# A change to a kernel

A Trainium2 kernel in Tile for eight cores. Each change is traced through the code before it is run; then its result is given, and at the end why.

## The inputs

From the reference program:

~~~python
D_MODEL = 2048
BATCH = 1
SEQ = 512
DEPTH = 1
CHUNK = 64
N_META = 16
FRONT_PAD = CHUNK - N_META
Q_BLOCK = 128
EPS = 1e-6
RET_WIDTH = D_MODEL // 2
RET_DV = 128
RET_HEADS = RET_WIDTH // RET_DV
RET_DK = 128
RET_QK = RET_HEADS * RET_DK
DIFF_WIDTH = D_MODEL // 2
DIFF_DH = 64
DIFF_DV = 2 * DIFF_DH
DIFF_HEADS = DIFF_WIDTH // DIFF_DV
DIFF_QK = DIFF_HEADS * 2 * DIFF_DH
MIX_WIDTH = RET_WIDTH + DIFF_WIDTH
IN_SIZES = [RET_QK, RET_QK, RET_WIDTH, RET_WIDTH, DIFF_QK, DIFF_QK, DIFF_WIDTH, DIFF_WIDTH]
IN_WIDTH = sum(IN_SIZES)
kernel_name = 'hymba_retention_diffattn_chunk_causal'
_drawn_inputs = setup_float32
def setup_float32(seed: int = 0) -> dict:
    key = jax.random.key(0)
    ks = jax.random.split(key, 13)
    f32 = jnp.float32
    return {
        'x': jax.random.normal(ks[0], (BATCH, SEQ, D_MODEL), f32),
        'meta_tokens': jax.random.normal(ks[1], (N_META, D_MODEL), f32),
        'norm_g': 1.0 + 0.01 * jax.random.normal(ks[2], (DEPTH, D_MODEL), f32),
        'w_in': jax.random.normal(ks[3], (DEPTH, D_MODEL, IN_WIDTH), f32) * D_MODEL ** -0.5,
        'w_out': jax.random.normal(ks[4], (DEPTH, MIX_WIDTH, D_MODEL), f32) * MIX_WIDTH ** -0.5,
        'ret_norm_g': 1.0 + 0.01 * jax.random.normal(ks[5], (DEPTH, RET_WIDTH), f32),
        'diff_norm_g': 1.0 + 0.01 * jax.random.normal(ks[6], (DEPTH, DIFF_WIDTH), f32),
        'lambda_q1': 0.1 * jax.random.normal(ks[7], (DEPTH, DIFF_DH), f32),
        'lambda_k1': 0.1 * jax.random.normal(ks[8], (DEPTH, DIFF_DH), f32),
        'lambda_q2': 0.1 * jax.random.normal(ks[9], (DEPTH, DIFF_DH), f32),
        'lambda_k2': 0.1 * jax.random.normal(ks[10], (DEPTH, DIFF_DH), f32),
        'final_norm_g': 1.0 + 0.01 * jax.random.normal(ks[11], (D_MODEL,), f32),
    }
def setup_float32(seed=0):
    import zlib
    import numpy as np
    out = dict(_drawn_inputs(seed))
    spreads = {}
    factors = {'norm_g': 5.747,
     'ret_norm_g': 55.812,
     'diff_norm_g': 64.0,
     'lambda_q1': 26.864,
     'lambda_k1': 41.952,
     'lambda_q2': 28.925,
     'lambda_k2': 43.862,
     'final_norm_g': 33.7}
    for name, (base, spread) in spreads.items():
        noise = np.random.default_rng([zlib.crc32(name.encode()), seed]).standard_normal(out[name].shape)
        drawn = base * np.exp(spread * noise) if base else spread * noise
        out[name] = __import__('jax').numpy.asarray(drawn.astype(out[name].dtype))
    for name, factor in factors.items():
        out[name] = (out[name] * factor).astype(out[name].dtype)
    return out
def setup_inputs():
    return {k: jnp.asarray(v).astype(jnp.bfloat16) for k, v in setup_float32(0).items()}
~~~

## The kernel

This version passes the check below.

~~~python
import numpy as np
import ml_dtypes
import concourse.bass as bass
from concourse import mybir
from concourse.libnrt import PhysicalAddress, logical_to_physical_core_id
from concourse.replica_groups import get_dma_mask_from_physical
BF = mybir.dt.bfloat16
U16 = mybir.dt.uint16
F32 = mybir.dt.float32
ACT = mybir.ActivationFunctionType
ALU = mybir.AluOpType
AX = mybir.AxisListType
D = 2048
KT = 16
NM = 16
PIECES = ((0, 2), (2, 4), (4, 8), (8, 12), (12, 14), (14, 16))
EPS = 1e-6
LAM_INIT = 0.8 - 0.6 * float(np.exp(-0.3 * 0))
NEG = -1e30
OCLIP = 2.0**66
OVER = 2.0**108
FSC = 2.0**-22
LMAX = 88.7
LAMCLIP = 2.0**115
def input_shard_spec():
    return {
        "x": (None, ("core_a", "core_b", "hbm"), None),
        "w_out": (None, None, ("core_a", "core_b", "hbm")),
        "ret_norm_g": (None, ("core_a", "core_b", "hbm")),
        "diff_norm_g": (None, ("core_a", "core_b", "hbm")),
        "final_norm_g": (("core_a", "core_b", "hbm"),),
    }
def _tables():
    bf = ml_dtypes.bfloat16
    p = np.arange(128)
    tab = np.zeros((8, 128, 1152), np.float32)
    lin = np.zeros((8, 2, 528), np.float32)
    pos = 48 + np.arange(528)
    for h in range(8):
        s8 = 2.0 ** (2 - h)
        t, s = p[:, None], p[None, :]
        c = np.where(s > t, -2.0 * s8 * (s - t), 0.0)
        c = np.where((t < 64) & (s >= 64), NEG, c)
        tab[h, :, :128] = c
        lg = np.log(np.float32(1.0 - 2.0 ** (-5.0 - h)))
        s, tt = p[:, None], np.arange(512)[None, :]
        dec = np.exp(lg * np.abs(tt - s)) * 128.0**-0.5
        dec = np.where((s >= 64) & (tt < 64), 0.0, dec)
        tab[h, :, 128:640] = dec
        tab[h, :NM, 640:] = np.exp(lg * ((64 + np.arange(512))[None, :] - (48 + np.arange(NM))[:, None])) * 128.0**-0.5
        lin[h, 0] = s8 * 64 * (pos // 64)
        lin[h, 1] = s8 * (pos % 64)
    return tab.astype(bf), lin.astype(bf)
def kernel(tc, ins, outs):
    nc = tc.nc
    out = outs[0]
    x, w_in, w_out = ins["x"], ins["w_in"], ins["w_out"]
    tab_np, lin_np = _tables()
    tab_d = nc.inline_tensor(tab_np, name="tab_const")
    lin_d = nc.inline_tensor(lin_np, name="lin_const")
    def after(inst, other, why):
        tc.add_manual_dep(inst.ins, other.ins.name, mybir.DependencyInfo(mybir.DependencyClass.Sync, mybir.DependencyReason.DATA), reason=why)
    with (
        tc.sbuf_pool(name="const", bufs=1) as cp,
        tc.sbuf_pool(name="work", bufs=3) as wk,
        tc.psum_pool(name="ptr", bufs=2) as ptr,
        tc.psum_pool(name="ppp", bufs=3) as ppp,
        tc.psum_pool(name="pat", bufs=3) as pat,
        tc.manual_schedule(),
    ):
        def psT(shape, nm, dt=BF):
            return ptr.tile(shape, dt, name=nm, tag="tr")
        def psP(shape, nm):
            return ppp.tile(shape, F32, name=nm, tag="pp")
        def psA(shape, nm):
            return pat.tile(shape, F32, name=nm, tag="at")
        xl = cp.tile([80, D], BF, name="xl")
        gv = cp.tile([16, 128], BF, name="gv")
        hgain = cp.tile([128, 2], BF, name="hgain")
        ws = {g: cp.tile([128, KT, 128], BF, name=f"w_{g}") for g in ("rq", "rk", "dq", "dk")}
        wv = cp.tile([128, KT, 256], BF, name="wv")
        wg = cp.tile([128, KT, 256], BF, name="wg")
        wo = cp.tile([128, KT, 256], BF, name="wo")
        tab = cp.tile([128, 1024], BF, name="tab")
        tabc = cp.tile([128, 128], BF, name="tabc")
        xa = cp.tile([64, 8, 256], BF, name="xa")
        xs = cp.tile([128, 4, 256], BF, name="xs")
        gfin = cp.tile([128, 256], BF, name="gfin")
        lqk = cp.tile([1, 4, 64], BF, name="lqk")
        qd0 = cp.tile([128, 512], BF, name="qd0")
        qd1 = cp.tile([128, 512], BF, name="qd1")
        kd0 = cp.tile([128, 528], BF, name="kd0")
        kd1 = cp.tile([128, 528], BF, name="kd1")
        xq = [cp.tile([128, k1 - k0, 528], BF, name=f"xq{q}") for q, (k0, k1) in enumerate(PIECES)]
        mineq = [cp.tile([128, k1 - k0, 64], BF, name=f"mineq{q}") for q, (k0, k1) in enumerate(PIECES)]
        rbc = cp.tile([128, 528], F32, name="rbc")
        rcol = cp.tile([128, 5], F32, name="rcol")
        rs2 = cp.tile([128, 1], F32, name="rs2")
        twin = cp.tile([64, 2, 64], F32, name="twin")
        dup = cp.tile([128, 64], BF, name="dup")
        rc8 = cp.tile([128, 8], F32, name="rc8")
        scl = cp.tile([128, 8, 2], F32, name="scl")
        rhl = cp.tile([128, 8], BF, name="rhl")
        dhl = cp.tile([128, 8, 64], BF, name="dhl")
        oneb = cp.tile([128, 128], BF, name="oneb")
        ev = [cp.tile([128, 8, 2, 128], BF, name=f"ev{i}") for i in range(4)]
        mine = [cp.tile([128, 2, 128], BF, name=f"mine{i}") for i in range(4)]
        fin = [cp.tile([128, 8, 260 if i == 3 else 258], U16, name=f"fin{i}") for i in range(4)]
        def wload(dst, sec, k0=0, k1=KT):
            src = w_in[0, k0 * 128:k1 * 128, bass.ds(pid * 128 + sec * 1024, 128)].rearrange("(k p) c -> p k c", p=128)
            return nc.sync.dma_start(out=dst, in_=src)
        nc.scalar.dma_start(out=xl[0:64, :], in_=x[0, :, :])
        nc.scalar.dma_start(out=gv[0:16, :], in_=ins["norm_g"][0, :].rearrange("(k p) -> k p", p=128))
        nc.scalar.dma_start(out=xl[64:80, :], in_=ins["meta_tokens"][:, :])
        idf = cp.tile([128, 128], F32, name="idf")
        idb = cp.tile([128, 128], BF, name="idb")
        onesf = cp.tile([128, 128], F32, name="onesf")
        mhalf = cp.tile([128, 2], F32, name="mhalf")
        vmT = cp.tile([128, 2, 128], BF, name="vmT")
        nc.gpsimd.memset(idf[:], 0.0)
        nc.gpsimd.affine_select(out=idf[:], in_=idf[:], compare_op=ALU.not_equal, fill=1.0, base=0, pattern=[[-1, 128]], channel_multiplier=1)
        groups = [list(range(8))]
        with tc.collective(replica_groups=groups, shared_outs=[t[:] for t in xq + ev + fin + [xa, rc8]], sems=16) as cc:
            here = pid = nc.partition_id()
            wload(ws["dq"][:, 0:8, :], 4, 0, 8)
            wload(ws["dk"][:, 0:4, :], 5, 0, 4)
            for j, nm in enumerate(("lambda_q1", "lambda_k1", "lambda_q2", "lambda_k2")):
                nc.sync.dma_start(out=lqk[:, j, :], in_=ins[nm][:, :])
            nc.scalar.preload_act_table(ACT.Exp)
            nc.vector.tensor_copy(out=idb[:], in_=idf[:])
            nc.vector.memset(mhalf[:], -0.5)
            nc.vector.memset(onesf[:], 1.0)
            nc.vector.memset(oneb[:], 1.0)
            nc.vector.tensor_copy(out=twin[:], in_=idf[0:64, 0:64].unsqueeze(1).to_broadcast([64, 2, 64]))
            nc.vector.tensor_tensor(out=dup[:], in0=idb[:, 0:64], in1=idb[:, 64:128], op=ALU.add)
            nc.vector.memset(kd1[0:64, :], 0.0)
            gT = cp.tile([128, 18], F32, name="gT")
            ssq = cp.tile([80, 1], F32, name="ssq")
            rs = cp.tile([80, 1], F32, name="rs")
            junk = cp.tile([80, D], BF, name="junk")
            nlam = cp.tile([128, 1], F32, name="nlam")
            dgx = cp.tile([80, 17], F32, name="dgx")
            acc = [psP([128, 512], "pj") for _ in range(3)] + [psA([128, 512], "pj")]
            def warm(n):
                for _ in range(n):
                    nc.tensor.matmul(acc[0][:, 0:128], lhsT=idb[:], rhs=idb[:], start=True, stop=True)
            warm(16)
            pg = psT([128, 16], "pg")
            nc.tensor.transpose(pg[:], gv[0:16, :], idb[0:16, 0:16])
            nc.vector.tensor_copy(out=gT[:, 0:16], in_=pg[:])
            nc.scalar.activation(out=junk[:], in_=xl[:], func=ACT.Square, accum_out=ssq[:])
            nc.vector.memset(dgx[:], 0.0)
            evq = []
            for q, (k0, k1) in enumerate(PIECES):
                n = k1 - k0
                if k0 % 4 == 0:
                    warm(6 * (k0 == 8))
                    pt = psT([128, 4, 64], "pt")
                    for k in range(k0, k0 + 4):
                        nc.tensor.transpose(pt[:, k - k0, :], xl[0:64, k * 128:(k + 1) * 128], idb[0:64, 0:64])
                o = k0 % 4
                gb = gT[:, k0:k1].unsqueeze(2).to_broadcast([128, n, 64])
                evq.append(nc.vector.tensor_tensor(out=mineq[q][:], in0=pt[:, o:o + n, :], in1=gb, op=ALU.mult))
            def send_x(q):
                inc = cc.remote_dma_broadcast_einops(xq[q][:, :, 16:528], mineq[q][:], remote_sem=cc.sems[q], repeat="R p k t -> S p k (R t)")
                cc.wait_inc(cc.sems[q], inc, acquire=[xq[q][:, :, 16:528]])
            for q in range(3):
                send_x(q)
            nc.vector.memset(qd1[0:64, :], 0.0)
            nc.vector.memset(qd1[0:2, :], 1.0)
            nc.gpsimd.tensor_scalar(out=rs[:], in0=ssq[:], scalar1=1.0 / D, scalar2=EPS, op0=ALU.mult, op1=ALU.add)
            nc.gpsimd.tensor_tensor(out=rs[:], in0=rs[:], in1=mhalf[0:80, 0:1], op=ALU.pow)
            diag = nc.vector.tensor_scalar(out=dgx[64:80, 0:16], in0=idf[64:80, 64:80], scalar1=rs[64:80, :], scalar2=None, op0=ALU.mult)
            nc.gpsimd.memset(rcol[:], 1.0)
            def meta():
                ptm = psT([128, 16, 16], "ptm")
                for k in range(KT):
                    nc.tensor.transpose(ptm[:, k, :], xl[64:80, k * 128:(k + 1) * 128], idb[64:80, 64:80])
                send_stats()
                send_x(3)
                for q, (k0, k1) in enumerate(PIECES):
                    gm = gT[:, k0:k1].unsqueeze(2).to_broadcast([128, k1 - k0, 16])
                    done = nc.vector.tensor_tensor(out=xq[q][:, :, 0:16], in0=ptm[:, k0:k1, :], in1=gm, op=ALU.mult)
                return done
            def lam():
                lneg = dgx[0:1, 16:17]
                lexp = cp.tile([1, 2], F32, name="lexp")
                lsum = cp.tile([1, 2], F32, name="lsum")
                ljunk = cp.tile([1, 64], F32, name="ljunk")
                for j in range(2):
                    nc.vector.scalar_tensor_tensor(out=ljunk[:], in0=lqk[:, 2 * j, :], scalar=1.0, in1=lqk[:, 2 * j + 1, :], op0=ALU.mult, op1=ALU.mult, accum_out=lsum[:, j:j + 1])
                nc.vector.tensor_scalar_min(out=lsum[:], in0=lsum[:], scalar1=LMAX)
                nc.scalar.activation(out=lexp[:], in_=lsum[:], func=ACT.Exp)
                nc.vector.scalar_tensor_tensor(out=lneg, in0=lexp[:, 1:2], scalar=-LAM_INIT, in1=lexp[:, 0:1], op0=ALU.add, op1=ALU.subtract)
                nc.vector.tensor_scalar(out=lneg, in0=lneg, scalar1=LAMCLIP, scalar2=-LAMCLIP, op0=ALU.min, op1=ALU.max)
            def spread():
                pr = psA([128, 17], "pr")
                nc.tensor.matmul(pr[:], lhsT=onesf[0:80, :], rhs=dgx[:], start=True, stop=True)
                done = nc.vector.tensor_copy(out=rbc[:, 0:16], in_=pr[:, 0:16])
                nc.vector.tensor_copy(out=nlam[:], in_=pr[:, 16:17])
                return done
            def send_stats():
                pr = psA([128, 1], "prs")
                nc.tensor.matmul(pr[:], lhsT=twin[:].rearrange("p a b -> p (a b)"), rhs=rs[0:64, :], start=True, stop=True)
                nc.vector.tensor_copy(out=rs2[:], in_=pr[:])
                inc = cc.remote_dma_broadcast_einops(rc8[:], rs2[:], remote_sem=cc.sems[6], repeat="R p o -> S p (R o)")
                cc.wait_inc(cc.sems[6], inc, acquire=[rc8[:]])
            def spread_x():
                nc.vector.tensor_copy(out=rhl[:], in_=rc8[:])
                nc.vector.tensor_tensor(out=rhl[64:128, :], in0=rc8[64:128, :], in1=rhl[64:128, :], op=ALU.subtract)
                nc.vector.tensor_tensor(out=dhl[:], in0=dup[:].unsqueeze(1).to_broadcast([128, 8, 64]), in1=rhl[:].unsqueeze(2).to_broadcast([128, 8, 64]), op=ALU.mult)
                pr = psA([128, 512], "prx")
                nc.tensor.matmul(pr[:], lhsT=oneb[:], rhs=dhl[:].rearrange("p r t -> p (r t)"), start=True, stop=True)
                nc.scalar.copy(out=rbc[:, 16:528], in_=pr[:])
                nc.vector.memset(qd0[64:128, :], 1.0)
                nc.vector.memset(scl[:], FSC * FSC)
            after(wload(ws["dk"][:, 4:8, :], 5, 4, 8), evq[2], "between the x quarters")
            wload(ws["dq"][:, 8:12, :], 4, 8, 12)
            rqT = cp.tile([128, 512], BF, name="rqT")
            rkT = cp.tile([128, 528], BF, name="rkT")
            def xcol(k, a, n):
                q = next(q for q, (k0, k1) in enumerate(PIECES) if k < k1)
                return xq[q][:, k - PIECES[q][0], a:a + n]
            QSPAN = ((16, 256), (272, 256))
            KSPAN = ((0, 272), (272, 256))
            def proj_T(ps, w, span, k0, k1):
                a, n = span
                for k in range(k0, k1):
                    mm = nc.tensor.matmul(ps[:, 0:n], lhsT=w[:, k, :], rhs=xcol(k, a, n), start=k == 0, stop=k == KT - 1)
                return mm
            def evac(dst, ps, p0, p1, span, c0):
                a, n = span
                nc.vector.tensor_tensor(out=dst[p0:p1, c0:c0 + n], in0=ps[p0:p1, 0:n], in1=rbc[p0:p1, a:a + n], op=ALU.mult)
            def evac2(dsts, ps, span, c0):
                a, n = span
                raw = cp.tile([128, n], F32, name=f"raw{c0}")
                nc.scalar.copy(out=raw[:], in_=ps[:, 0:n])
                for p0, dst in zip((0, 64), dsts):
                    nc.gpsimd.tensor_tensor(out=dst[p0:p0 + 64, c0:c0 + n], in0=raw[p0:p0 + 64, :], in1=rbc[p0:p0 + 64, a:a + n], op=ALU.mult)
            plan = [("dq", QSPAN[0]), ("dk", KSPAN[0]), ("dk", KSPAN[1]), ("dq", QSPAN[1])]
            for q, (k0, k1) in enumerate(PIECES):
                for p, m in {0: ((0, 0), (0, 3)), 1: ((1, 0), (1, 3), (0, 1), (0, 2), (1, 1), (1, 2))}.get(q, [(q, m) for m in (0, 3, 1, 2)]):
                    k0, k1 = PIECES[p]
                    if q == 3 and m == 1:
                        spread_x()
                    if q == 2 and m == 1:
                        sent = spread()
                        after(nc.gpsimd.memset(vmT[:], 0.0), sent, "behind the x exchange")
                        send_x(4)
                        after(wload(ws["dk"][:, 12:14, :], 5, 12, 14), sent, "behind the x exchange")
                        wload(ws["dq"][:, 14:16, :], 4, 14, 16)
                        wload(ws["dk"][:, 14:16, :], 5, 14, 16)
                    mm = proj_T(acc[m], ws[plan[m][0]], plan[m][1], k0, k1)
                    if q == 3 and m == 0:
                        after(nc.gpsimd.memset(vmT[:, :, 16:17], 0.0), mm, "behind the weights")
                        send_x(5)
                    if q == 3 and m == 3:
                        last = mm
                if q == 0:
                    cols = meta()
                    lam()
                    after(wload(ws["dk"][:, 8:12, :], 5, 8, 12), cols, "between the x quarters")
                    wload(ws["dq"][:, 12:14, :], 4, 12, 14)
                    nc.sync.dma_start(out=kd0[64:66, :], in_=lin_d[bass.ds(pid, 1), :, :].rearrange("o p f -> (o p) f"))
                    nc.sync.dma_start(out=kd1[0:2, :], in_=lin_d[bass.ds(pid, 1), :, :].rearrange("o p f -> (o p) f"))
            after(wload(ws["rk"][:, 0:2, :], 1, 0, 2), last, "behind the x exchange")
            wload(ws["rk"][:, 2:4, :], 1, 2, 4)
            wload(ws["rk"][:, 4:8, :], 1, 4, 8)
            nc.sync.dma_start(out=tabc[:], in_=tab_d[bass.ds(pid, 1), :, 0:128].rearrange("o p f -> (o p) f"))
            wload(ws["rk"][:, 8:12, :], 1, 8, 12)
            wload(ws["rk"][:, 12:16, :], 1, 12, 16)
            for k in (0, 8):
                wload(ws["rq"][:, k:k + 8, :], 0, k, k + 8)
            for k in (0, 8):
                wload(wv[:, k:k + 8, 0:128], 2, k, k + 8)
                wload(wv[:, k:k + 8, 128:256], 6, k, k + 8)
            nc.sync.dma_start(out=tab[:], in_=tab_d[bass.ds(pid, 1), :, 128:1152].rearrange("o p f -> (o p) f"))
            nc.sync.dma_start(out=hgain[:, 0:1], in_=ins["ret_norm_g"][0, :].rearrange("(p o) -> p o", o=1))
            nc.sync.dma_start(out=hgain[:, 1:2], in_=ins["diff_norm_g"][0, :].rearrange("(p o) -> p o", o=1))
            for h in range(2):
                nc.sync.dma_start(out=rcol[64 * h:64 * h + 64, 0:4], in_=rc8[0:64, h::2])
            nc.sync.dma_start(out=rcol[0:16, 4:5], in_=rs[64:80, :])
            wload(wg[:, :, 0:128], 3)
            wload(wg[:, :, 128:256], 7)
            nc.sync.dma_start(out=wo[:], in_=w_out[0].rearrange("(k p) c -> p k c", p=128))
            nc.sync.dma_start(out=gfin[:], in_=ins["final_norm_g"].rearrange("(o c) -> o c", o=1).to_broadcast([128, 256]))
            AT = {}
            ST = {}
            def scores(i, comps, pools):
                nk = 16 + 128 * (i + 1)
                pieces = [(0, nk)] if nk <= 512 else [(0, 272), (272, nk)]
                if 0 in comps:
                    ST[i] = (wk.tile([128, 2, 2], F32, name="l", tag="l", bufs=4), {}, len(pieces))
                l, P, npc = ST[i]
                ps, mx, bias = {}, {}, {}
                for c in comps:
                    q, k, kp = (qd0, kd0, 66) if c == 0 else (qd1, kd1, 128)
                    for j, (a, b) in enumerate(pieces):
                        ps[c, j] = pools.pop(0)([128, 512], "sc")
                        nc.tensor.matmul(ps[c, j][:, 0:b - a], lhsT=q[0:kp, 128 * i:128 * i + 128], rhs=k[0:kp, a:b], start=True, stop=True)
                for c in comps:
                    a, b = pieces[-1]
                    diag = ps[c, npc - 1][:, b - a - 128:b - a]
                    nc.vector.tensor_tensor(out=diag, in0=diag, in1=tabc[:], op=ALU.add)
                for c in comps:
                    mx[c] = wk.tile([128, 2], F32, name="mx", tag="mx", bufs=4)
                    for j, (a, b) in enumerate(pieces):
                        nc.vector.tensor_reduce(out=mx[c][:, j:j + 1], in_=ps[c, j][:, 0:b - a], axis=AX.X, op=ALU.max)
                for c in comps:
                    bias[c] = wk.tile([128, 1], F32, name="bias", tag="bias", bufs=4)
                    if npc == 2:
                        nc.vector.tensor_scalar(out=bias[c][:], in0=mx[c][:, 0:1], scalar1=mx[c][:, 1:2], scalar2=-0.125, op0=ALU.max, op1=ALU.mult)
                    else:
                        nc.vector.tensor_scalar(out=bias[c][:], in0=mx[c][:, 0:1], scalar1=-0.125, scalar2=None, op0=ALU.mult)
                for c in comps:
                    P[c] = wk.tile([128, 528], BF, name=f"P{c}", tag=f"P{c}", bufs=3)
                    for j, (a, b) in enumerate(pieces):
                        nc.scalar.activation(out=P[c][:, a:b], in_=ps[c, j][:, 0:b - a], func=ACT.Exp, scale=0.125, bias=bias[c][:], accum_out=l[:, c, j:j + 1])
            CW = {}
            def weights(i):
                l, P, npc = ST[i]
                nk = 16 + 128 * (i + 1)
                r = wk.tile([128, 2], F32, name="r", tag="r", bufs=4)
                if npc == 2:
                    nc.vector.tensor_tensor(out=r[:], in0=l[:, :, 0], in1=l[:, :, 1], op=ALU.add)
                    nc.vector.reciprocal(out=r[:], in_=r[:])
                else:
                    nc.vector.reciprocal(out=r[:], in_=l[:, :, 0])
                t1 = wk.tile([128, 528], F32, name="t1", tag="t1", bufs=2)
                t0 = wk.tile([128, 528], F32, name="t0", tag="t0", bufs=2)
                cw = wk.tile([128, 528], BF, name="cw", tag="cw", bufs=3)
                nc.gpsimd.tensor_scalar(out=t1[:, 0:nk], in0=P[1][:, 0:nk], scalar1=r[:, 1:2], scalar2=nlam[:], op0=ALU.mult, op1=ALU.mult)
                nc.gpsimd.tensor_scalar(out=t0[:, 0:nk], in0=P[0][:, 0:nk], scalar1=r[:, 0:1], scalar2=None, op0=ALU.mult)
                nc.gpsimd.tensor_tensor(out=cw[:, 0:nk], in0=t0[:, 0:nk], in1=t1[:, 0:nk], op=ALU.add)
                CW[i] = cw
            def combine(i):
                at = cp.tile([128, 128 * (i + 2)], BF, name=f"at{i}")
                blocks = [0] + [16 + 128 * j for j in range(i + 1)]
                pt = psT([128, 128 * (i + 2)], "pat")
                for m, a in enumerate(blocks):
                    nc.tensor.transpose(pt[:, 128 * m:128 * m + 128], CW[i][:, a:a + 128], idb[:])
                nc.scalar.copy(out=at[:], in_=pt[:])
                AT[i] = at
            pk = [psT([128, 512], "pk", F32) for _ in range(2)]
            proj_T(pk[0], ws["rk"], KSPAN[0], 0, 4)
            proj_T(pk[1], ws["rk"], KSPAN[1], 0, 4)
            evac(qd0, acc[0], 0, 64, QSPAN[0], 0)
            evac(kd0, acc[1], 0, 64, KSPAN[0], 0)
            evac(qd1, acc[0], 64, 128, QSPAN[0], 0)
            evac(kd1, acc[1], 64, 128, KSPAN[0], 0)
            evac2((qd0, qd1), acc[3], QSPAN[1], 256)
            evac2((kd0, kd1), acc[2], KSPAN[1], 272)
            scores(0, (0, 1), [psA, psA])
            proj_T(pk[0], ws["rk"], KSPAN[0], 4, 8)
            proj_T(pk[1], ws["rk"], KSPAN[1], 4, 8)
            scores(1, (0, 1), [psP, psP])
            proj_T(pk[0], ws["rk"], KSPAN[0], 8, 16)
            nc.scalar.copy(out=rkT[:, 0:272], in_=pk[0][:, 0:272])
            weights(0)
            scores(2, (0, 1), [psA, psA])
            proj_T(pk[1], ws["rk"], KSPAN[1], 8, 16)
            weights(1)
            nc.scalar.copy(out=rkT[:, 272:528], in_=pk[1][:, 0:256])
            pq = [psP([128, 512], "pq")]
            proj_T(pq[0], ws["rq"], QSPAN[0], 0, 8)
            scores(3, (0,), [psA, psP])
            weights(2)
            combine(0)
            proj_T(pq[0], ws["rq"], QSPAN[0], 8, 16)
            scores(3, (1,), [psA, psA])
            evac(rqT, pq[0], 0, 128, QSPAN[0], 0)
            pq.append(psP([128, 512], "pq"))
            proj_T(pq[1], ws["rq"], QSPAN[1], 0, 8)
            weights(3)
            combine(1)
            proj_T(pq[1], ws["rq"], QSPAN[1], 8, 16)
            evac(rqT, pq[1], 0, 128, QSPAN[1], 256)
            V = {}
            vm = cp.tile([128, 256], BF, name="vm")
            AR = {}
            PV = {}
            arm = cp.tile([128, 512], BF, name="arm")
            def values(i, k0=0, k1=KT):
                if k0 == 0:
                    PV[i] = psP([128, 512], "pv")
                for k in range(k0, k1):
                    nc.tensor.matmul(PV[i][:, 0:256], lhsT=xcol(k, 16 + 128 * i, 128), rhs=wv[:, k, :], start=k == 0, stop=k == KT - 1)
                if k1 == KT:
                    v = cp.tile([128, 256], BF, name=f"v{i}")
                    nc.scalar.activation(out=v[:], in_=PV[i][:, 0:256], func=ACT.Copy, scale=rcol[:, i:i + 1])
                    V[i] = v
            def ret_scores(j):
                n = 512 - 128 * j
                ps = psA([128, 512], "rsc")
                nc.tensor.matmul(ps[:, 0:n], lhsT=rkT[:, 16 + 128 * j:144 + 128 * j], rhs=rqT[:, 128 * j:512], start=True, stop=True)
                ar = cp.tile([128, n], BF, name=f"ar{j}")
                nc.vector.scalar_tensor_tensor(out=ar[:], in0=ps[:, 0:n], scalar=rcol[:, j:j + 1], in1=tab[:, 0:n], op0=ALU.mult, op1=ALU.mult)
                AR[j] = ar
            values(0, 0, 8)
            ret_scores(0)
            values(0, 8, 16)
            combine(2)
            ret_scores(1)
            psm = psP([128, 2, 16], "pvm")
            for h in range(2):
                for k in range(KT):
                    nc.tensor.matmul(psm[:, h, :], lhsT=wv[:, k, 128 * h:128 * h + 128], rhs=xcol(k, 0, 16), start=k == 0, stop=k == KT - 1)
            nc.vector.tensor_tensor(out=vmT[:, :, 0:16], in0=psm[:], in1=rbc[:, 0:16].unsqueeze(1).to_broadcast([128, 2, 16]), op=ALU.mult)
            ps = psA([128, 512], "rscm")
            nc.tensor.matmul(ps[:], lhsT=rkT[:, 0:128], rhs=rqT[:], start=True, stop=True)
            nc.vector.scalar_tensor_tensor(out=arm[:], in0=ps[:], scalar=rcol[:, 4:5], in1=tab[:, 512:1024], op0=ALU.mult, op1=ALU.mult)
            nc.vector.tensor_scalar(out=gT[:, 16:17], in0=hgain[:, 0:1], scalar1=0.5, scalar2=None, op0=ALU.mult)
            nc.vector.tensor_scalar(out=gT[:, 17:18], in0=hgain[:, 1:2], scalar1=0.5 * (1.0 - LAM_INIT), scalar2=None, op0=ALU.mult)
            values(1, 0, 8)
            pt = psT([128, 2, 128], "pvt")
            for h in range(2):
                nc.tensor.transpose(pt[:, h, :], vmT[:, h, :], idb[:])
            nc.scalar.copy(out=vm[:], in_=pt[:].rearrange("p h e -> p (h e)"))
            ret_scores(2)
            ret_scores(3)
            values(1, 8, 16)
            onT = [cp.tile([128, 2, 128], BF, name=f"onT{i}") for i in range(4)]
            ON = {}
            def attend(i):
                at = AT[i]
                po = psA([128, 256], "po")
                nc.tensor.matmul(po[:, 128:256], lhsT=at[:, 0:128], rhs=vm[:, 128:256], start=True, stop=False)
                for j in range(i + 1):
                    nc.tensor.matmul(po[:, 128:256], lhsT=at[:, 128 * (j + 1):128 * (j + 2)], rhs=V[j][:, 128:256], start=False, stop=j == i)
                nc.tensor.matmul(po[:, 0:128], lhsT=arm[:, 128 * i:128 * i + 128], rhs=vm[:, 0:128], start=True, stop=False)
                for j in range(i + 1):
                    nc.tensor.matmul(po[:, 0:128], lhsT=AR[j][:, 128 * (i - j):128 * (i - j) + 128], rhs=V[j][:, 0:128], start=False, stop=j == i)
                st = wk.tile([128, 6], F32, name="st", tag="st", bufs=4)
                mv = wk.tile([128, 3], F32, name="mv", tag="mv", bufs=4)
                sc = wk.tile([128, 2], F32, name="sc2", tag="sc2", bufs=4)
                jk = wk.tile([128, 128], F32, name="jk", tag="jk", bufs=2)
                dss = wk.tile([128, 1], F32, name="dss", tag="dss", bufs=4)
                od = wk.tile([128, 128], F32, name="od", tag="od", bufs=2)
                on = wk.tile([128, 256], BF, name="on", tag="on", bufs=2)
                nc.vector.tensor_scalar(out=od[:], in0=po[:, 128:256], scalar1=OCLIP, scalar2=-OCLIP, op0=ALU.min, op1=ALU.max)
                nc.scalar.activation(out=jk[:], in_=od[:], func=ACT.Square, scale=2.0**-10, accum_out=dss[:])
                nc.vector.bn_stats(out=st[:], in_=po[:, 0:128])
                nc.vector.bn_aggr(out=mv[:, 0:2], in_=st[:])
                nc.vector.tensor_scalar(out=mv[:, 2:3], in0=dss[:], scalar1=OVER, scalar2=2.0**13, op0=ALU.min, op1=ALU.mult)
                nc.vector.tensor_scalar(out=sc[:], in0=mv[:, 1:3], scalar1=EPS, scalar2=None, op0=ALU.add)
                nc.gpsimd.tensor_tensor(out=sc[:], in0=sc[:], in1=mhalf[:], op=ALU.pow)
                nc.vector.scalar_tensor_tensor(out=sc[:, 1:2], in0=dss[:], scalar=OVER, in1=sc[:, 1:2], op0=ALU.is_lt, op1=ALU.mult)
                nc.vector.tensor_scalar(out=on[:, 128:256], in0=od[:], scalar1=sc[:, 1:2], scalar2=None, op0=ALU.mult)
                nc.vector.tensor_scalar(out=on[:, 0:128], in0=po[:, 0:128], scalar1=mv[:, 0:1], scalar2=sc[:, 0:1], op0=ALU.subtract, op1=ALU.mult)
                ON[i] = on
            def turn(i):
                pt = psT([128, 2, 128], "pon")
                for h in range(2):
                    nc.tensor.transpose(pt[:, h, :], ON[i][:, 128 * h:128 * h + 128], idb[:])
                for h in range(2):
                    nc.scalar.activation(out=onT[i][:, h, :], in_=pt[:, h, :], func=ACT.Copy, scale=gT[:, 16 + h:17 + h])
            PG = {}
            def gate_mm(i, h):
                if h == 0:
                    PG[i] = psP([128, 2, 128], "pgate")
                for k in range(KT):
                    nc.tensor.matmul(PG[i][:, h, :], lhsT=wg[:, k, 128 * h:128 * h + 128], rhs=xcol(k, 16 + 128 * i, 128), start=k == 0, stop=k == KT - 1)
            def gate_mix(i):
                a = 16 + 128 * i
                z = wk.tile([128, 2, 128], BF, name="z", tag="z", bufs=2)
                th = wk.tile([128, 2, 128], BF, name="th", tag="th", bufs=2)
                zo = wk.tile([128, 2, 128], BF, name="zo", tag="zo", bufs=2)
                nc.vector.tensor_tensor(out=z[:], in0=PG[i][:], in1=rbc[:, a:a + 128].unsqueeze(1).to_broadcast([128, 2, 128]), op=ALU.mult)
                nc.scalar.activation(out=th[:], in_=z[:], func=ACT.Tanh, scale=0.5)
                nc.vector.tensor_tensor(out=zo[:], in0=z[:], in1=onT[i][:], op=ALU.mult)
                nc.vector.scalar_tensor_tensor(out=mine[i][:], in0=th[:], scalar=1.0, in1=zo[:], op0=ALU.add, op1=ALU.mult)
                inc = cc.remote_dma_broadcast_einops(ev[i][:].rearrange("p r h t -> p r (h t)"), mine[i][:].rearrange("p h t -> p (h t)"), remote_sem=cc.sems[7 + i], repeat="R p f -> S p R f")
                cc.wait_inc(cc.sems[7 + i], inc, acquire=[ev[i][:]])
            PY = {}
            COLS = (((0, 256),), ((0, 192), (192, 64)))
            def outproj(i, h=0):
                c0, w = COLS[i == 3][h]
                py = psP([128, 256], "py")
                if i == 3:
                    nc.tensor.matmul(py[:, 0:w], lhsT=idb[:], rhs=xs[:, i, c0:c0 + w], start=True, stop=False)
                for k in range(KT):
                    nc.tensor.matmul(py[:, 0:w], lhsT=ev[i][:, k % 8, k // 8, :], rhs=wo[:, k, c0:c0 + w], start=i < 3 and k == 0, stop=k == KT - 1)
                y = py
                if i < 3:
                    y = wk.tile([128, 256], F32, name="y", tag="y", bufs=2)
                    nc.vector.tensor_tensor(out=y[:], in0=py[:, 0:256], in1=xs[:, i, :], op=ALU.add)
                PY[i, h] = y
                if i == 3 and h == 0:
                    gain(i)
                if h == 0:
                    hj = wk.tile([128, 256], BF, name="hj", tag="hj", bufs=2)
                    nc.scalar.activation(out=hj[:, 0:w], in_=y[:, 0:w], func=ACT.Square, scale=D**-0.5, accum_out=fin[i][:, 0, 256:258].bitcast(F32))
            def gain(i, h=0):
                c0, w = COLS[i == 3][h]
                y = PY[i, h]
                if h == 1:
                    yc = wk.tile([128, 64], F32, name="yc", tag="yc", bufs=1)
                    hj = wk.tile([128, 64], F32, name="hk", tag="hk", bufs=1)
                    nc.vector.tensor_copy(out=yc[:], in_=y[:, 0:w])
                nc.vector.tensor_tensor(out=fin[i][:, 0, c0:c0 + w].bitcast(BF), in0=y[:, 0:w], in1=gfin[:, c0:c0 + w], op=ALU.mult)
                if h == 1:
                    nc.vector.scalar_tensor_tensor(out=hj[:], in0=yc[:], scalar=1.0 / D, in1=yc[:], op0=ALU.mult, op1=ALU.mult, accum_out=fin[i][:, 0, 258:260].bitcast(F32))
            def gather(tiles):
                for arm in tc.SwitchCoreId([mybir.EngineType.Pool], n=128):
                    me = arm.logical % 8
                    if me == 0:
                        continue
                    to = logical_to_physical_core_id(arm.logical - me, 0, trn_type="TRN2")
                    pa = PhysicalAddress.from_phys(to)
                    for i in tiles:
                        cc.remote_dma(fin[i][:, me, :], fin[i][:, 0, :], remote_sem=cc.sems[11 + i], pid=pa.pnc, routing_id=pa.rid, dma_engine_mask=get_dma_mask_from_physical(arm.pa.phys, to))
            FS = {}
            def factor(i):
                cc.wait_inc(cc.sems[11 + i], 80, acquire=[fin[i][:, 1:, :]])
                fs = wk.tile([128, 1], F32, name="fs", tag="fs", bufs=4)
                nh = 2 if i == 3 else 1
                sq = wk.tile([128, 8, nh], F32, name="sq", tag="sq", bufs=2)
                nc.vector.scalar_tensor_tensor(out=sq[:], in0=fin[i][:, :, 256:].bitcast(F32), scalar=EPS / (8 * nh), in1=scl[:, :, 0:nh], op0=ALU.add, op1=ALU.mult, accum_out=fs[:])
                if i == 0:
                    nc.gpsimd.tensor_tensor(out=fs[:], in0=fs[:], in1=mhalf[:, 0:1], op=ALU.pow)
                else:
                    nc.vector.reciprocal(out=fs[:], in_=fs[:])
                    nc.scalar.activation(out=fs[:], in_=fs[:], func=ACT.Sqrt)
                FS[i] = fs
            def store(i, a, b, eng, issue=nc.sync):
                ot = wk.tile([128, 8, 256], BF, name="ot", tag="ot", bufs=10)
                src, dst = fin[i][:, a:b, 0:256].bitcast(BF), ot[:, 0:b - a, :]
                if eng is nc.scalar:
                    nc.scalar.activation(out=dst, in_=src, func=ACT.Copy, scale=FS[i][:])
                else:
                    nc.vector.tensor_scalar(out=dst, in0=src, scalar1=FS[i][:], scalar2=None, op0=ALU.mult)
                rows = out[0, 128 * i:128 * i + 128, :].rearrange("p (r f) -> p r f", r=8)
                issue.dma_start(out=rows[:, a:b, :], in_=dst)
            OT = {}
            attend(0)
            inc = cc.remote_dma_broadcast_einops(xa[:], xl[0:64, :].rearrange("p (s f) -> p s f", s=8), remote_sem=cc.sems[15], rearrange="R p S f -> S p R f")
            cc.wait_inc(cc.sems[15], inc, acquire=[xa[:]])
            for h in range(2):
                nc.sync.dma_start(out=xs[64 * h:64 * h + 64, :, :], in_=xa[:, h::2, :])
            values(2)
            combine(3)
            attend(1)
            values(3)
            turn(0)
            attend(2)
            gate_mm(0, 0)
            turn(1)
            attend(3)
            gate_mm(0, 1)
            gate_mix(0)
            turn(2)
            gate_mm(1, 0)
            gate_mm(1, 1)
            gate_mix(1)
            gate_mm(2, 0)
            turn(3)
            gate_mm(2, 1)
            gate_mix(2)
            gate_mm(3, 0)
            gate_mm(3, 1)
            gate_mix(3)
            nc.vector.tensor_scalar(out=gfin[:], in0=gfin[:], scalar1=FSC, scalar2=None, op0=ALU.mult)
            nc.scalar.preload_act_table(ACT.Sqrt)
            outproj(0)
            gain(0)
            outproj(1)
            gain(1)
            gather((0, 1))
            with tc.If(here == 0):
                factor(0)
            outproj(2)
            with tc.If(here == 0):
                store(0, 0, 8, nc.vector)
            gain(2)
            with tc.If(here == 0):
                factor(1)
                store(1, 0, 4, nc.vector)
                store(1, 4, 8, nc.scalar)
            outproj(3, 0)
            outproj(3, 1)
            gain(3, 1)
            gather((2, 3))
            with tc.If(here == 0):
                factor(2)
                store(2, 0, 4, nc.vector)
                store(2, 4, 8, nc.vector)
                factor(3)
                store(3, 0, 2, nc.vector)
                store(3, 6, 8, nc.scalar, nc.scalar)
                store(3, 2, 6, nc.vector)
~~~

## The check

Each version is built for the chip and then run in the instruction-level simulator with its race detector on. The run must end, and the outputs must be finite and agree with the reference within bounds. A version can fail by a data race, a semaphore race, a deadlock, NaN or inf, wrong values, a read of memory that it has not written, or a refusal by the build. The simulator fills memory that was never written with NaN and refuses most reads of bytes that still belong to an earlier tile. Tile gives a tile its slot at its first write; tiles of one tag take their slots in the order in which the code first writes them, while other ready work may be reordered; a deadlock over slots is found when the kernel is built.

## Change 1, to the kernel above

~~~diff
--- before.py
+++ after.py
@@ -239,7 +239,7 @@
                     nc.gpsimd.tensor_tensor(out=dst[p0:p0 + 64, c0:c0 + n], in0=raw[p0:p0 + 64, :], in1=rbc[p0:p0 + 64, a:a + n], op=ALU.mult)
             plan = [("dq", QSPAN[0]), ("dk", KSPAN[0]), ("dk", KSPAN[1]), ("dq", QSPAN[1])]
             for q, (k0, k1) in enumerate(PIECES):
-                for p, m in {0: ((0, 0), (0, 3)), 1: ((1, 0), (1, 3), (0, 1), (0, 2), (1, 1), (1, 2))}.get(q, [(q, m) for m in (0, 3, 1, 2)]):
+                for p, m in {0: ((0, 0), (0, 3)), 1: ((1, 0), (1, 3), (0, 1), (0, 2), (1, 1), (1, 2))}.get(q, [(q, m) for m in ((0, 3, 1, 2) if q < 5 else (0, 3))]):
                     k0, k1 = PIECES[p]
                     if q == 3 and m == 1:
                         spread_x()
@@ -249,7 +249,7 @@
                         send_x(4)
                         after(wload(ws["dk"][:, 12:14, :], 5, 12, 14), sent, "behind the x exchange")
                         wload(ws["dq"][:, 14:16, :], 4, 14, 16)
-                        wload(ws["dk"][:, 14:16, :], 5, 14, 16)
+                        wload(ws["dk"][:, 14:15, :], 5, 14, 15)
                     mm = proj_T(acc[m], ws[plan[m][0]], plan[m][1], k0, k1)
                     if q == 3 and m == 0:
                         after(nc.gpsimd.memset(vmT[:, :, 16:17], 0.0), mm, "behind the weights")
@@ -263,7 +263,11 @@
                     wload(ws["dq"][:, 12:14, :], 4, 12, 14)
                     nc.sync.dma_start(out=kd0[64:66, :], in_=lin_d[bass.ds(pid, 1), :, :].rearrange("o p f -> (o p) f"))
                     nc.sync.dma_start(out=kd1[0:2, :], in_=lin_d[bass.ds(pid, 1), :, :].rearrange("o p f -> (o p) f"))
-            after(wload(ws["rk"][:, 0:2, :], 1, 0, 2), last, "behind the x exchange")
+            for k in (14, 15):
+                for m in (1, 2):
+                    proj_T(acc[m], ws[plan[m][0]], plan[m][1], k, k + 1)
+            after(wload(ws["dk"][:, 15:16, :], 5, 15, 16), last, "behind the x exchange")
+            wload(ws["rk"][:, 0:2, :], 1, 0, 2)
             wload(ws["rk"][:, 2:4, :], 1, 2, 4)
             wload(ws["rk"][:, 4:8, :], 1, 4, 8)
             nc.sync.dma_start(out=tabc[:], in_=tab_d[bass.ds(pid, 1), :, 0:128].rearrange("o p f -> (o p) f"))
~~~

### Trace

1. The diff, in order.
   - Hunk 1: for q = 5 the list becomes m in (0, 3). The projections of dk for k = 14, 15 (m = 1, 2, PSUM tiles `acc[1]`, `acc[2]`) leave the loop.
   - Hunk 2: the third load after `spread()` now fills `ws["dk"][:, 14:15, :]` instead of 14:16, from rows 1792 to 1919 of `w_in`.
   - Hunk 3: after the loop, four one-tile calls of `proj_T` for k = 14, 15 and m = 1, 2. Then a load of `ws["dk"][:, 15:16, :]` with the manual edge on `last`; the first `rk` load loses that edge and follows it. No tag, semaphore or tile is new.

2. Hunk 1, the loop by hand. q = 0 gives (0,0), (0,3). q = 1 gives six calls, which bring m = 1, 2 through k = 0..3. q = 2, 3, 4 give (q,0), (q,3), (q,1), (q,2), so m = 1, 2 reach k = 13. q = 5 now gives (5,0), (5,3), which end `acc[0]` and `acc[3]` at k = 15. Does anything tied to m = 1 at q = 5 vanish? The hooks are `q == 3 and m == 1`, `q == 2 and m == 1`, `q == 3 and m == 0` and `q == 3 and m == 3`. All sit below 5, so `spread_x()`, `send_x(4)`, `send_x(5)` and `last = mm` all still run.

3. Accumulation of `acc[1]` and `acc[2]`. `start=k == 0, stop=k == KT - 1` sees k = 0, ..., 13 in the loop, then 14 and 15 afterwards. Order per group is still ascending, with one start and one stop. The three `pp` tiles and the one `at` tile of `acc` are separate tiles, and the Trainium skill's PSUM page says a first matmul clears bits only in its own bank and the quadrants written. Alternating m = 1 and m = 2 therefore does not disturb either sum. The interleaving closes.

4. Operands of the four calls. k = 14, m = 1: `ws["dk"][:, 14, :]` against `xcol(14, 0, 272)`, which resolves to `xq[5][:, 0, 0:272]`. k = 15, m = 2: `ws["dk"][:, 15, :]` against `xq[5][:, 1, 272:528]`. The x side is written by `meta()` (columns 0:16) and by `send_x(5)` with its wait, issued at q = 3. That closes.

5. Hunk 2, the writers of `ws["dk"]` in code order: 0:4 at the start, 4:8 after `send_x` of the first pieces, 8:12 at the end of q = 0, 12:14 and 14:15 at q = 2. So k = 14 has a writer before its read. The source shape for 14:15 is 128 rows, giving [128, 1, 128], which matches the destination.

6. Who writes `ws["dk"][:, 15, :]` before the k = 15 calls read it? The only remaining writer is `after(wload(ws["dk"][:, 15:16, :], 5, 15, 16), last, ...)`, and it stands after the loop `for k in (14, 15):`. Dependencies come from the access history in code order: the matmuls of k = 15 are traced first, as reads, and the load second, as a write. The edge between them is therefore write-after-read: the load must wait for the matmuls, not the other way round.

7. Could the manual edge turn that round? It makes the load wait on `last`, the m = 3 matmul of q = 3. It delays the load and adds nothing that holds the k = 15 matmuls. Could the load simply run early, being ready after `last`? The tracked read of the same bytes forbids it. On every schedule the matmul of k = 15, m = 1 therefore reads 128 columns of tile 15 that nobody has filled. `ws["dk"]` comes from `cp` with bufs=1 and its own name, so no earlier contents are there either; the simulator's fill is NaN.

8. Is there a cycle from that? The load waits for the matmuls and for `last`; the matmuls wait only for earlier loads and `xq[5]`. No cycle. The `rk` loads follow on the same sync queue; `pk` matmuls read `rk` later in code and get ordinary read-after-write waits. Losing the manual edge on `rk` 0:2 costs timing only.

9. Weighing. Loop hooks, accumulation flags, the 14:15 load and the `rk` loads hold. The fault is the read of `ws["dk"][:, 15, :]` ahead of its only load, certain on every schedule. If it were not stopped at the matmul, NaN would run through `kd0` and `kd1` into the scores; the read itself is met first. The forecast is a failure as a read of memory never written.

Verdict before the run: it reads memory that it has not written, or goes out of bounds (chance of passing: 2 in 100).

### Result

The version read memory that it had not written, or went out of bounds.

~~~text
concourse.bass_interp.WorkerFailure: Worker process crashed during simulation: 2 (exit code 1), 4 (exit code 1), 5 (exit code 1), 6 (exit code 1), 7 (exit code 1), 8 (exit code 1)
Worker 2 raised RuntimeError: Attempt to read data for sbuf tensor w_dk_117 (id: 12) accessed memory that's uninitialized
(The other workers' errors are in this exception's `raised`, and on stderr.)
~~~

## Trying a fix

Step 6 found it: `w_dk_117` (id 12) in worker 2's message is `ws["dk"]`, whose tile 15 is read by the k = 15 calls before its only load. The repair must trace that load first; placed just before the loop, it keeps the split and the edge on `last`.

~~~diff
--- before.py
+++ after.py
@@ -264,8 +264,8 @@
                     nc.sync.dma_start(out=kd0[64:66, :], in_=lin_d[bass.ds(pid, 1), :, :].rearrange("o p f -> (o p) f"))
                     nc.sync.dma_start(out=kd1[0:2, :], in_=lin_d[bass.ds(pid, 1), :, :].rearrange("o p f -> (o p) f"))
+            after(wload(ws["dk"][:, 15:16, :], 5, 15, 16), last, "behind the x exchange")
             for k in (14, 15):
                 for m in (1, 2):
                     proj_T(acc[m], ws[plan[m][0]], plan[m][1], k, k + 1)
-            after(wload(ws["dk"][:, 15:16, :], 5, 15, 16), last, "behind the x exchange")
             wload(ws["rk"][:, 0:2, :], 1, 0, 2)
             wload(ws["rk"][:, 2:4, :], 1, 2, 4)
~~~

The load becomes the write that the k = 15 matmuls wait for, so tiles 0 to 15 of `ws["dk"]` all have a writer before their readers. `last` is a q = 3 matmul, earlier on the tensor queue than the k = 15 calls, so the new wait closes no cycle. The `rk` loads still follow on the sync queue. Counts, tiles and accumulation flags stay as they were, and no second fault is visible. Chance of passing: 96 in 100.

The patched version passed the check.

The pass confirms that the four late calls, the 14:15 load and the moved 15:16 load work together; no run tested any of them alone, and the patched version was not run on a chip. The patch cures the fault: the k = 15 matmuls now wait for their weights. It gives up no part of the change, since the split and the edge on `last` stay.

## Why change 1 failed

Dependencies follow the order in which the code traces accesses; the rule comes from Tile's tracking. A read traced before a write makes the write wait, and an edge on the write only delays it further. In the passing kernel the load of 14:16 was traced at q == 2, before every read of tile 15. On a chip (not run) the matmul would multiply by whatever SBUF held in tile 15, giving wrong keys in `kd0` and `kd1` unless those bytes happened to be the right weights; the code's order settles that the read comes before the load.

The trace in hindsight. The forecast was right. Step 6 decided it, by finding the only writer of tile 15 traced behind its readers, and step 7 rightly denied that the edge on `last` could let the load in early. The first run bears out step 7's claim that no earlier contents stand in that slot, and it reached the read, as step 8's finding of no cycle allows. The patched version passed with only the load's place moved, which agrees with step 9: the loop hooks, accumulation flags, 14:15 load and `rk` loads hold.

To carry over. When a weight load is split and part of it moves later, list for each k-tile its writer and its first reader in code order; a manual edge on the load does not make an earlier-traced reader wait for it.
